# A change to a kernel

A Trainium2 kernel in Tile. Each change is traced through the code before it is run; then its result is given, and at the end why.

## The inputs

From the reference program:

~~~python
D_MODEL = 1024
BATCH = 1
SEQ = 512
DEPTH = 2
N_EVEN = (DEPTH + 1) // 2
N_ODD = DEPTH // 2
RMS_EPS = 1e-6
A_HEADS = 8
A_KV_HEADS = 2
A_HEAD_DIM = 64
A_WINDOW = 128
B_HEADS = 4
B_KEY_DIM = 64
B_VAL_DIM = 128
B_GATE_RANK = 16
B_GATE_TAU = 16.0
B_CHUNK = 64
C_HEADS = 8
C_HEAD_DIM = 128
C_BLOCK = 256
C_TOPK = 3
C_ROW_BLOCK = 128
REL_BUCKETS = 32
REL_MAX_DIST = 128
REL_HEADS = 8
MOE_GROUPS = 4
MOE_EXPERTS_PER_GROUP = 8
MOE_EXPERTS = MOE_GROUPS * MOE_EXPERTS_PER_GROUP
MOE_TOPK = 2
MOE_HIDDEN = 512
MOE_ROW_BLOCK = 128
EVEN_SPLITS = (A_HEADS * A_HEAD_DIM, A_KV_HEADS * A_HEAD_DIM, A_KV_HEADS * A_HEAD_DIM,
               B_HEADS * B_KEY_DIM, B_HEADS * B_KEY_DIM, B_HEADS * B_VAL_DIM,
               B_HEADS * B_VAL_DIM, B_GATE_RANK)
EVEN_IN = sum(EVEN_SPLITS)
EVEN_MIX = A_HEADS * A_HEAD_DIM + B_HEADS * B_VAL_DIM
ODD_MIX = C_HEADS * C_HEAD_DIM
kernel_name = 'hybrid_swa_gla_moba_hmoe_block'
_drawn_inputs = setup_inputs
def setup_inputs(seed: int = 0) -> dict:
    key = jax.random.key(seed)
    ks = iter(jax.random.split(key, 32))
    D = D_MODEL
    def nrm(shape, s):
        return jax.random.normal(next(ks), shape, jnp.float32) * s
    return {
        'x': nrm((BATCH, SEQ, D), 1.0),
        'c': nrm((BATCH, D), 1.0),
        'rel_bias': nrm((REL_BUCKETS, REL_HEADS), 0.5),
        'ada_w': nrm((DEPTH, D, 6 * D), 0.5 * D ** -0.5),
        'ada_b': nrm((DEPTH, 6 * D), 0.02),
        'norm1_w': 1.0 + nrm((DEPTH, D), 0.05),
        'norm2_w': 1.0 + nrm((DEPTH, D), 0.05),
        'even_w_in': nrm((N_EVEN, D, EVEN_IN), D ** -0.5),
        'even_w_out': nrm((N_EVEN, EVEN_MIX, D), EVEN_MIX ** -0.5),
        'a_q_norm': 1.0 + nrm((N_EVEN, A_HEAD_DIM), 0.05),
        'a_k_norm': 1.0 + nrm((N_EVEN, A_HEAD_DIM), 0.05),
        'a_sinks': nrm((N_EVEN, A_HEADS), 0.5),
        'b_gate_up': nrm((N_EVEN, B_GATE_RANK, B_HEADS * B_KEY_DIM), B_GATE_RANK ** -0.5),
        'b_gate_bias': nrm((N_EVEN, B_HEADS * B_KEY_DIM), 0.1),
        'b_out_norm': 1.0 + nrm((N_EVEN, B_VAL_DIM), 0.05),
        'odd_w_in': nrm((N_ODD, D, 3 * ODD_MIX), D ** -0.5),
        'odd_w_out': nrm((N_ODD, ODD_MIX, D), ODD_MIX ** -0.5),
        'c_q_norm': 1.0 + nrm((N_ODD, C_HEAD_DIM), 0.05),
        'c_k_norm': 1.0 + nrm((N_ODD, C_HEAD_DIM), 0.05),
        'moe_w_group': nrm((DEPTH, D, MOE_GROUPS), D ** -0.5),
        'moe_b_group': nrm((DEPTH, MOE_GROUPS), 0.01),
        'moe_w_expert': nrm((DEPTH, D, MOE_EXPERTS), D ** -0.5),
        'moe_b_expert': nrm((DEPTH, MOE_EXPERTS), 0.01),
        'moe_w1': nrm((DEPTH, MOE_EXPERTS, D, MOE_HIDDEN), D ** -0.5),
        'moe_w3': nrm((DEPTH, MOE_EXPERTS, D, MOE_HIDDEN), D ** -0.5),
        'moe_w2': nrm((DEPTH, MOE_EXPERTS, MOE_HIDDEN, D), MOE_HIDDEN ** -0.5),
    }
def setup_inputs(seed=0):
    import zlib
    import numpy as np
    out = dict(_drawn_inputs(seed))
    spreads = {}
    factors = {'a_q_norm': 8.0,
     'a_k_norm': 7.074,
     'a_sinks': 46.208,
     'b_gate_bias': 4.244,
     'b_out_norm': 4.119,
     'c_q_norm': 8.0,
     'c_k_norm': 8.0,
     'moe_b_group': 8.0,
     'moe_b_expert': 7.882}
    for name, (base, spread) in spreads.items():
        noise = np.random.default_rng([zlib.crc32(name.encode()), seed]).standard_normal(out[name].shape)
        drawn = base * np.exp(spread * noise) if base else spread * noise
        out[name] = jnp.asarray(drawn.astype(out[name].dtype))
    for name, factor in factors.items():
        out[name] = (out[name] * factor).astype(out[name].dtype)
    return out
~~~

## The kernel

This version passes the check below. Parts that the changes do not touch are left out, as marked.

~~~python
from contextlib import ExitStack
from collections import deque
import concourse.bass as bass
import concourse.tile as tile
from concourse import mybir
from concourse._compat import with_exitstack
F32 = mybir.dt.float32
F32R = mybir.dt.float32r
BF16 = mybir.dt.bfloat16
I32 = mybir.dt.int32
AF = mybir.ActivationFunctionType
OP = mybir.AluOpType
AX = mybir.AxisListType
DRAM = bass.MemoryType.DRAM
PSUM = bass.MemoryType.PSUM
P = 128
D = 1024
T = 512
KT = D // P
NT = T // P
E = 32
WIN = 64
HID = 512
NEG = -1.0e30
BIG = 4096.0
GSPLIT = 2
COMB_END = ((), (), (), (0, 2), (4, 6), (1, 3), (5, 7), ())
COMB = ((), (), (), (), (0, 2), (), (4, 6), ())
class Ring:
    def __init__(self, nc):
        self.nc = nc
        self.free = deque()
# ... lines 33 to 35 left out
    def add(self, tiles, kind):
        for t in tiles:
            self.free.append((t, kind))
        self.pump()
    def drop(self, kind):
        self.free = deque(f for f in self.free if f[1] != kind)
        assert all(v[1] != kind for v in self.loaded.values())
    def push(self, key, fill, kinds="AB"):
        self.pending.append((key, fill, kinds))
    def pump(self):
        while self.pending:
            key, fill, kinds = self.pending[0]
            slot = next((f for f in self.free if f[1] in kinds), None)
            if slot is None:
                return
            self.free.remove(slot)
            self.pending.popleft()
            fill(slot[0])
            self.loaded[key] = slot
    def get(self, key):
        self.pump()
        return self.loaded[key][0]
    def done(self, key):
        self.free.append(self.loaded.pop(key))
        self.pump()
@with_exitstack
def tile_hybrid_block(ctx, tc, a, out):
    nc = tc.nc
    V, S, G, PE, SP = nc.vector, nc.scalar, nc.gpsimd, nc.tensor, nc.sync
    def pool(stack, name, bufs=1, side="left", space=None):
        kw = dict(name=name, bufs=bufs)
        if space is not None:
# ... lines 68 to 77 left out
    ident, umat, slotrow, down32, below = cf[:, 0:128], cf[:, 128:256], cf[:, 256:384], cf[:, 384:416], cf[:, 416:544]
# ... lines 79 to 86 left out
    wr = cst.tile([P, KT, 36], F32, name="wr")
    br = cst.tile([P, 36], F32, name="br")
    def load_small():
        G.dma_start(sinkb, a["a_sinks"][0:1, :].broadcast_to([P, 8]))
        G.dma_start(farb, a["rel_bias"][31:32, :].broadcast_to([P, 8]))
    def load_router(l):
        S.dma_start(wr[:, :, 0:4], a["moe_w_group"][l].rearrange("(k p) g -> p k g", p=P))
        S.dma_start(wr[:, :, 4:36], a["moe_w_expert"][l].rearrange("(k p) g -> p k g", p=P))
        S.dma_start(br[:, 0:4], a["moe_b_group"][l:l + 1, :].broadcast_to([P, 4]))
        S.dma_start(br[:, 4:36], a["moe_b_expert"][l:l + 1, :].broadcast_to([P, 32]))
# ... lines 97 to 101 left out
    base = cst.tile([P, 1], F32, name="base")
# ... lines 103 to 107 left out
    ring, aring = Ring(nc), Ring(nc)
    NA, NC, NB = 3, 2, 10
    slots_c = []
    def q_ada_cols(j, c):
        def fill(t):
            SP.dma_start(t, a["ADAC"][4 * j + c])
        ring.push(("adac", j, c), fill, "CTA")
    ada = deque()
    def q_ada(l, j):
        for k in range(KT):
            def fill(t, k=k):
                SP.dma_start(t, a["ada_w"][l, 128 * k:128 * k + 128, 1024 * j:1024 * j + 1024])
            aring.push((l, j, k), fill, "C")
            ada.append((l, j, k))
    slot_of = {key: n for n, key in enumerate(_win_slots())}
    def q_cols(key, n):
        for i in range(KT * n // 2048):
            def fill(t, i=i):
                SP.dma_start(t, a["WIN"][slot_of[key, i]])
            yield (key, i), fill
    def q_wout(l):
        for i in range(4):
# ... lines 130 to 144 stand in the diff
    def plan():
        kvq = list(q_cols("kvq", 512))
        for c in range(4):
            for j in (1, 0):
                q_ada_cols(j, c)
            if c % 2 == 0:
                q_list([kvq[c // 2]])
# ... lines 152 to 164 stand in the diff
        v = sm.tile([P, n], F32, name=f"rv_{tag}")
        y = sm.tile([P, n], F32, name=f"ry_{tag}")
        t = sm.tile([P, n], F32, name=f"rt_{tag}")
        V.tensor_scalar(v, ss, inv, 1e-6, op0=OP.mult, op1=OP.add)
        S.activation(t, v, AF.Ln)
        S.activation(y, t, AF.Exp, scale=-0.5)
        V.scalar_tensor_tensor(t, y, -0.5, y, op0=OP.mult, op1=OP.mult)
        V.tensor_tensor(t, t, v, OP.mult)
        r = y if out is None else out
        V.scalar_tensor_tensor(r, t, 1.5, y, op0=OP.add, op1=OP.mult)
        return r
    acc_of, g1_of, ada_end = {}, [], deque()
# ... lines 177 to 179 left out
    def ada_cols(tmp, ps, condb, quart, j, c):
        key = ("adac", j, c)
        w = ring.get(key).rearrange("p (k c) -> p k c", k=8)
        acc = tmp.tile([P, 256], F32, name="adac", bufs=2)
# ... lines 184 to 195 left out
        ring.done(key)
# ... lines 197 to 203 left out
    def ada_finish(tmp, ps):
        while ada_end:
            lm, j = ada_end.popleft()
            acc, brow = acc_of[lm, j]
            if j in (2, 5):
                p = None
                for h in range(2):
                    hs = slice(512 * h, 512 * h + 512)
                    G.tensor_tensor(acc[0:1, hs], acc[0:1, hs], brow[h], OP.add)
# ... lines 213 to 234 left out
    def ada_step(tmp, ps, n=1):
        for _ in range(n):
# ... lines 237 to 240 left out
            w = aring.get(key)
            if k == 0:
                ada_finish(tmp, ps)
                rows = [tmp.tile([1, 512], F32, name="adarow", bufs=2) for _ in range(2 * (j in (2, 5)))]
                for h, row in enumerate(rows):
                    S.dma_start(row, a["ada_b"][lm:lm + 1, 1024 * j + 512 * h:1024 * j + 512 * h + 512])
                acc_of[lm, j] = tmp.tile([P, D], F32, name="adaacc"), rows
# ... lines 248 to 253 left out
            aring.done(key)
            if k == KT - 1:
                ada_end.append((lm, j))
        if not ada:
            ada_finish(tmp, ps)
# ... lines 259 to 263 left out
    for l in range(2):
        s1, s2 = "left", "right"
        with ExitStack() as att:
            hp = pool(att, f"hT{l}", side=s2)
            hTh = hp.tile([P, KT, T], F32R, name=f"hTh{l}")
            hTl = hp.tile([P, KT, T], F32R, name=f"hTl{l}")
            ppP = pool(att, f"ppP{l}", bufs=4, space=PSUM)
            ppA = pool(att, f"ppA{l}", bufs=4, space=PSUM)
            com = pool(att, f"com{l}", side=s2)
            sm = pool(att, f"sm{l}", bufs=4, side=s2)
            g1_of.append(com.tile([P, D], F32, name="g1"))
            def split_w(src):
                hi = com.tile([P, 512], F32R, name="whi", bufs=2)
                lo = com.tile([P, 512], F32R, name="wlo", bufs=2)
                S.copy(hi, src)
                G.tensor_tensor(lo, src, hi.bitcast(F32), OP.subtract)
                return hi, lo
            def tiles_first(first, high, low):
                for i in range(NT):
                    high(i, slice(128 * i, 128 * i + 128))
                    if not first:
                        low(i, slice(128 * i, 128 * i + 128))
                for i in range(NT * first):
                    low(i, slice(128 * i, 128 * i + 128))
            def proj_tok(key, n_ada):
                banks = [ppP.tile([P, 512], F32, name="pp") for _ in range(NT)]
                for k in range(KT):
                    hi, lo = split_w(ring.get((key, k // 4)).rearrange("p (k c) -> p k c", k=4)[:, k % 4, :])
# ... lines 292 to 296 left out
                    if k % 4 == 3:
                        ring.done((key, k // 4))
                return banks
            def proj_T(get, m, n_ada):
                bank = ppP.tile([P, 512], F32, name="pp")
                for q in range(2):
                    hi = com.tile([P, 4, 128], F32R, name="whi", bufs=2)
                    lo = com.tile([P, 4, 128], F32R, name="wlo", bufs=2)
                    src = get(q)
                    S.copy(hi[:, :, 0:m], src)
                    G.tensor_tensor(lo[:, :, 0:m], src, hi[:, :, 0:m].bitcast(F32), OP.subtract)
# ... lines 308 to 314 left out
            def head_norm(src, nh, hd, dst):
                sq = com.tile([P, 512], F32, name="sq", bufs=2)
                S.activation(sq[:, 0:nh * hd], src, AF.Square)
                st = sm.tile([P, nh], F32, name=f"st{nh}")
                V.tensor_reduce(st, sq[:, 0:nh * hd].rearrange("p (h d) -> p h d", h=nh), axis=AX.X, op=OP.add)
                r = rsqrt(sm, st, nh, 1.0 / hd, f"h{nh}")
                V.tensor_tensor(dst, src.rearrange("p (h d) -> p h d", h=nh),
                                r.unsqueeze(2).broadcast_to([P, nh, hd]), OP.mult)
# ... lines 323 to 326 left out
            if l == 0:
                per = pool(att, "per0", side=s1)
                oAh = per.tile([P, 4, T], F32R, name="oAh")
                oAl = per.tile([P, 4, T], F32R, name="oAl")
                vb = per.tile([P, NT, 512], F32, name="vb")
                kbT = per.tile([P, 2, T], F32, name="kbT")
                qbT = per.tile([P, 2, T], F32, name="qbT")
# ... lines 334 to 336 left out
            else:
                qkp = pool(att, "qk1", side=s2)
                per = pool(att, "per1", side=s1)
                qg1 = qkp.tile([P, 4, T], F32, name="qg1")
                kg1 = qkp.tile([P, 4, T], F32, name="kg1")
                oA = [per.tile([P, 4, T], F32R, name=f"o{n}") for n in ("Ah", "Al")]
                strip1 = per.tile([P, 4, 256], F32, name="strip1")
            with ExitStack() as ln:
                tmp = pool(ln, f"lnt{l}", side=s1)
                if l == 0:
                    rowsb = tmp.tile([45, P], F32, name="rowsb")
                    SP.dma_start(rowsb, a["ROWS"])
                    SP.dma_start(cf, a["CF"][:, 0:544])
                    condb = tmp.tile([P, KT, 32], F32, name="condb")
                    quart = tmp.tile([P, 1], F32, name="quart")
                    S.dma_start(quart, a["CF"][:, 544:545])
                    adabr = tmp.tile([96, P], F32, name="adabr")
                    for i in range(NT):
                        (SP, S)[i % 2].dma_start(x_t[:, i, :], a["x"][0, 128 * i:128 * i + 128, :])
                    SP.dma_start(adabr, a["ada_b"].rearrange("l (j p) -> (l j) p", p=P))
                    slots_c += [wA.tile([P, 2048], F32, name=f"wC{i}") for i in range(NC)]
                    slots_a = [wA.tile([P, 2048], F32, name=f"wA{i}") for i in range(NA)]
                    ring.add(slots_c, "C")
                    ring.add([tmp.tile([P, 2048], F32, name=f"wT{i}") for i in range(2)], "T")
                    ring.add(slots_a, "A")
                    relb = tmp.tile([33, 8], F32, name="relb")
                    V.memset(relb, 1.0)
                    G.dma_start(relb[0:32, :], a["rel_bias"])
                    G.dma_start(wab, a["WAB"])
# ... lines 366 to 370 left out
                    S.activation(e8, cols[:, 0:8], AF.Exp, scale=-1.0)
# ... lines 372 to 374 left out
                    V.tensor_copy(condb, cond.unsqueeze(2).broadcast_to([P, KT, 32]))
# ... lines 376 to 381 left out
                xn = tmp.tile([P, NT, D], F32, name="xn")
                for i in range(NT):
                    S.activation(xn[:, i, :], x_t[:, i, :], AF.Square, accum_out=ss[:, i:i + 1])
                with tc.high_priority():
                    r = rsqrt(sm, ss, NT, 1.0 / D, "ln")
                    for h in range(2):
                        hs = slice(512 * h, 512 * h + 512)
                        for i in range(NT):
                            if i % 2:
                                S.activation(xn[:, i, hs], x_t[:, i, hs], AF.Identity, scale=r[:, i:i + 1])
# ... lines 392 to 394 left out
                for k in range(KT):
                    if l == 0 and k % 2 == 0:
                        ada_cols(tmp, ppA, condb, quart, 1, k // 2)
                        ada_cols(tmp, ppA, condb, quart, 0, k // 2)
                    p = transpose_to(ppA, [xn[:, i, 128 * k:128 * k + 128] for i in range(NT)])
                    t = tmp.tile([P, T], F32, name="ht", bufs=2)
                    S.activation(hTh[:, k, :], p, AF.Identity, scale=sc[:, k:k + 1], bias=sh[:, k:k + 1])
                    if l == 0:
                        S.activation(t, p, AF.Identity, scale=sc[:, k:k + 1], bias=sh[:, k:k + 1])
                    else:
                        V.tensor_scalar(t, p, sc[:, k:k + 1], sh[:, k:k + 1], op0=OP.mult, op1=OP.add)
                    (G if k % 2 or l == 0 else V).tensor_tensor(hTl[:, k, :], t, hTh[:, k, :].bitcast(F32), OP.subtract)
                if l == 0:
                    for h in range(2):
                        hs = slice(384 * h, 384 * h + 384)
                        cb = com.tile([33, 512], F32, name="raw", bufs=2)
                        G.dma_start(cb[:, 0:384], a["CB"][:, hs])
# ... lines 412 to 417 left out
            if l == 0:
                load_router(0)
                ring.drop("C")
                ring.drop("T")
# ... lines 422 to 429 left out
            def out_a(c2, oh, ol):
                banks = [ppP.tile([P, 512], F32, name="pp") for _ in range(NT)]
                for k in range(4):
                    w = ring.get(("wo", l, k // 2)).rearrange("p (k c) -> p k c", k=2)[:, k % 2, :]
# ... lines 434 to 471 left out
            def norm2(tmp, i):
# ... lines 473 to 476 left out
                xT = []
# ... lines 478 to 491 left out
            if l == 0:
# ... lines 493 to 553 left out
                with ExitStack() as sw:
# ... lines 555 to 560 left out
                    def swa_a(g2, n):
# ... lines 562 to 581 left out
                        for kv in range(2):
                            for gg in range(2):
                                c4 = 2 * kv + gg
                                S.activation(lg[:, kv, gg, 0:nk], lg[:, kv, gg, 0:nk], AF.Exp,
                                             bias=m4[:, c4:c4 + 1], scale=1.0, accum_out=den[:, c4:c4 + 1])
# ... lines 587 to 597 left out
                    def swa_b(g2, n, lg):
                        nb = 1 if n == 0 else 2
                        pt = swp.tile([P, 2, 2, 256], F32, name="pt", bufs=2)
                        for gg in range(2):
                            p2 = transpose_to(ppA, [lg[:, kv, gg, 128 * b:128 * b + 128]
                                                    for kv in range(2) for b in range(nb)])
                            S.copy(pt[:, :, 0:nb, 128 * gg:128 * gg + 128],
                                   p2[:, 0:256 * nb].rearrange("p (v b q) -> p v b q", v=2, b=nb))
                        po = ppA.tile([P, 512], F32, name="pa")
                        for b in range(nb):
                            for kv in range(2):
                                PE.matmul(po[64 * kv:64 * kv + 64, 0:256],
                                          va[:, n - nb + 1 + b, 64 * kv:64 * kv + 64], pt[:, kv, b, :],
                                          start=(b == 0), stop=(b == nb - 1), skip_group_check=True)
                        hi = oAh[:, 2 * g2:2 * g2 + 2, 128 * n:128 * n + 128]
                        src = po[:, 0:256].rearrange("p (g q) -> p g q", g=2)
                        S.copy(hi, src)
                        V.tensor_tensor(oAl[:, 2 * g2:2 * g2 + 2, 128 * n:128 * n + 128], src, hi.bitcast(F32),
                                        OP.subtract)
                    last = None
                    for n in range(NT):
                        for g2 in range(2):
                            lg = swa_a(g2, n)
                            if last is not None:
                                swa_b(*last)
                            ada_step(com, ppA, 2)
                            last = (g2, n, lg)
                    swa_b(*last)
# ... lines 626 to 628 left out
                srb = gp.tile([P, 4, T], F32, name="srb")
# ... lines 630 to 634 left out
                for c in range(7):
                    i, r0 = c // 2, 64 * (c % 2)
                    p = ppA.tile([P, 512], F32, name="pa")
                    for pr in range(2):
                        for hh in range(2):
                            PE.matmul(p[64 * hh:64 * hh + 64, 128 * pr:128 * pr + 128],
                                      kd[r0:r0 + 64, i, 128 * pr + 64 * hh:128 * pr + 64 * hh + 64],
                                      vb[r0:r0 + 64, i, 256 * pr + 128 * hh:256 * pr + 128 * hh + 128],
                                      start=True, stop=True, skip_group_check=True)
                    for pr in range(2):
                        V.scalar_tensor_tensor(st[:, c + 1, pr, :], st[:, c, pr, :], dec[:, pr, c:c + 1],
                                               p[:, 128 * pr:128 * pr + 128], op0=OP.mult, op1=OP.add)
                for hh in range(4):
                    def get(q, hh=hh):
                        return ring.get(("rb", q)).rearrange("p (k c) -> p k c", k=4)[:, :, 128 * hh:128 * hh + 128]
                    b = proj_T(get, 128, 0)
                    s1t = com.tile([P, 512], F32, name="sq", bufs=2)
                    S.activation(s1t, b, AF.Exp, scale=-1.0)
                    S.activation(s1t, s1t, AF.Ln, bias=1.0, scale=1.0)
                    S.activation(s1t, s1t, AF.Exp, scale=-1.0)
                    V.scalar_tensor_tensor(srb[:, hh, :], b, cols[:, 42:43], s1t, op0=OP.mult, op1=OP.mult)
                for q in range(2):
                    ring.done(("rb", q))
                op_ = pool(glo, "oTB", side=s2)
                oBh = op_.tile([P, 4, T], F32R, name="oBh")
                oBl = op_.tile([P, 4, T], F32R, name="oBl")
                at_of, stg_of = {}, {}
                def gla_a(i):
                    ts = slice(128 * i, 128 * i + 128)
                    at = at_of[i] = gp.tile([P, 4, 128], F32, name="at", bufs=2)
                    pa2 = [ppA.tile([P, 512], F32, name="pa") for _ in range(2)]
                    for hh in range(4):
                        pr, od = hh // 2, hh % 2
                        PE.matmul(pa2[od][:, 128 * pr:128 * pr + 128], kbT[64 * od:64 * od + 64, pr, ts],
                                  qbT[64 * od:64 * od + 64, pr, ts], start=True, stop=True)
                    for od in range(2):
                        V.tensor_tensor(at[:, od::2, :], pa2[od][:, 0:256].rearrange("p (h q) -> p h q", h=2),
                                        umat.unsqueeze(1).broadcast_to([P, 2, 128]), OP.mult)
                def gla_b(i):
                    at = at_of.pop(i)
                    stg = stg_of[i] = com.tile([P, 4, 128], F32, name="stg", bufs=2)
                    for od in range(2):
                        po = ppA.tile([P, 512], F32, name="pa")
                        for pr in range(2):
                            hh, hs = 2 * pr + od, slice(128 * pr, 128 * pr + 128)
                            PE.matmul(po[:, hs], at[:, hh, :], vb[:, i, 128 * hh:128 * hh + 128],
                                      start=True, stop=False, skip_group_check=True)
                            for r in range(2):
# ... lines 683 to 685 left out
                                PE.matmul(po[64 * r:64 * r + 64, hs],
                                          qbT[64 * od:64 * od + 64, pr, 64 * c:64 * c + 64],
                                          st[64 * od:64 * od + 64, c, pr, :], start=False, stop=True,
                                          skip_group_check=True)
                        head_norm(po[:, 0:256], 2, 128, stg[:, od::2, :])
                def gla_c(i):
# ... lines 692 to 694 left out
                    ob = com.tile([P, 4, 128], F32, name="sq", bufs=2)
                    V.tensor_tensor(ob, p.rearrange("p (h t) -> p h t", h=4), srb[:, :, ts], OP.mult)
                    S.copy(oBh[:, :, ts], ob)
                    V.tensor_tensor(oBl[:, :, ts], ob, oBh[:, :, ts].bitcast(F32), OP.subtract)
# ... lines 699 to 729 left out
            else:
# ... lines 731 to 733 left out
                qg = [g0p.tile([P, 4, T], F32, name="qg0"), qg1]
                kg = [g0p.tile([P, 4, T], F32, name="kg0"), kg1]
# ... lines 736 to 758 left out
                def unit_a(g, i, hh):
# ... lines 760 to 765 left out
                    if nf:
                        m0 = sm.tile([P, 1], F32, name="m0")
                        V.tensor_tensor_reduce(lg[:, 0:nf], p[:, 0:nf], farb[:, h:h + 1].broadcast_to([P, nf]), 1.0,
# ... lines 769 to 773 left out
                    S.activation(lg[:, 0:nk], lg[:, 0:nk], AF.Exp, bias=m1, scale=1.0, accum_out=dn)
# ... lines 775 to 777 left out
                def unit_b(g, i, hh, lg):
# ... lines 779 to 782 left out
                    po = ppA.tile([P, 512], F32, name="pa")
                    for j in range(i + 1):
                        PE.matmul(po[:, 0:128], vts[g][:, j, 128 * hh:128 * hh + 128], pt[:, 128 * j:128 * j + 128],
                                  start=(j == 0), stop=(j == i))
                    ts = slice(128 * i, 128 * i + 128)
                    oh, ol = oT[g]
                    S.copy(oh[:, hh, ts], po[:, 0:128])
                    V.tensor_tensor(ol[:, hh, ts], po[:, 0:128], oh[:, hh, ts].bitcast(F32), OP.subtract)
                def units(g, i):
                    last = None
                    for hh in range(4):
                        lg = unit_a(g, i, hh)
                        if last is not None:
                            unit_b(*last)
                        last = (g, i, hh, lg)
                    unit_b(*last)
# ... lines 799 to 814 left out
                oB = [g1p.tile([P, 4, T], F32R, name=f"o{n}") for n in ("Bh", "Bl")]
# ... lines 816 to 831 left out
                out_b(1, *oB)
                out_b(0, *oB)
                norm2(l2t, 1)
                norm2(l2t, 0)
                l2s.close()
        aring.drop("C")
        ring.add(slots_c, "C")
        moe = ctx.enter_context(ExitStack())
        h2p = pool(moe, f"h2{l}", side=s2)
        h2h = h2p.tile([P, NT, D], F32R, name=f"h2h{l}")
        h2l = h2p.tile([P, NT, D], F32R, name=f"h2l{l}")
        wB = pool(moe, f"wB{l}", side=s1)
# ... lines 844 to 852 stand in the diff
            def rtile(shape, name, dt=F32):
                return rp.tile([P] + shape, dt, name=name)
            def bc(ap, n):
                return ap.unsqueeze(2).broadcast_to([P, NT, n])
            pw = ps.tile([P, 512], F32, name="busy", bufs=1)
            for _ in range(5):
                tc.keep_in_program_order(PE.matmul(pw, ones, cf[:, 0:512], start=True, stop=True))
            for i in tiles:
                S.activation(h2h[:, i, :], x_t[:, i, :], AF.Identity, scale=r2[:, i:i + 1])
                if i != tiles[3]:
                    t = rp.tile([P, D], F32, name="hx", bufs=2)
                    S.activation(t, x_t[:, i, :], AF.Identity, scale=r2[:, i:i + 1])
                    G.tensor_tensor(h2l[:, i, :], t, h2h[:, i, :].bitcast(F32), OP.subtract)
            def first_max(src, m, w, f, g):
                t, n = src.shape[1], src.shape[2]
                m, w, f = m[:, g], w[:, g, :], f[:, g]
                wide = [P, t, n]
                V.tensor_reduce(m, src, axis=AX.X, op=OP.max)
                V.tensor_tensor(w, src, m.unsqueeze(2).broadcast_to(wide), OP.is_equal)
                V.tensor_tensor(w, w, down32[:, 0:n].unsqueeze(1).broadcast_to(wide), OP.mult)
                V.tensor_reduce(f, w, axis=AX.X, op=OP.max)
                V.tensor_tensor(w, w, f.unsqueeze(2).broadcast_to(wide), OP.is_equal)
# ... lines 875 to 877 left out
            ml, mk1, mk2 = (rtile([NT, E], n) for n in ("ml", "mk1", "mk2"))
            mkb = rtile([NT, E], "mkb", BF16)
            for g in ((slice(0, 3), slice(3, 4)), (slice(1, 4), slice(0, 1)))[l]:
# ... lines 881 to 883 left out
                V.tensor_tensor(ml[:, g, :].rearrange("p t (g e) -> p t g e", g=4),
                                lgt[:, g, 4:36].rearrange("p t (g e) -> p t g e", g=4),
                                goh[:, g, :].unsqueeze(3).broadcast_to([P, nt, 4, 8]), OP.add)
                first_max(ml[:, g, :], v1, mk1, fst, g)
                V.scalar_tensor_tensor(ml[:, g, :], mk1[:, g, :], 2 * NEG, ml[:, g, :], op0=OP.mult, op1=OP.add)
                first_max(ml[:, g, :], v2, mk2, fst, g)
                V.tensor_tensor(mkb[:, g, :], mk1[:, g, :], mk2[:, g, :], OP.add)
            pr_ = ps.tile([P, NT, E], F32, name="prk")
            for i in range(NT):
                for i2_ in range(i + 1):
                    PE.matmul(pr_[:, i, :], trib if i2_ == i else onesb, mkb[:, i2_, :], start=(i2_ == 0), stop=(i2_ == i))
            pc = ps.tile([P, E], F32, name="pcn")
            for i in range(NT):
# ... lines 897 to 904 stand in the diff
            pg = rtile([NT], "pg")
            V.tensor_reduce(pg, ge, axis=AX.X, op=OP.add)
            V.reciprocal(pg, pg)
            ex = rtile([NT], "ex")
            tc.keep_in_program_order(V.tensor_tensor(ex, v2, v1, OP.subtract))
            S.activation(ex, ex, AF.Exp)
            g_1 = rtile([NT], "g_1")
            V.tensor_scalar(g_1, ex, 1.0, None, op0=OP.add)
            V.reciprocal(g_1, g_1)
# ... lines 914 to 922 stand in the diff
        def select(rdx, m, tag):
            sel = (mu if tag else mt).tile([P, NT, m], F32R, name=f"sel{tag}")
            ne = m // WIN
            V.tensor_tensor(sel.rearrange("p i (e s) -> p i e s", e=ne),
                            slotrow[:, 0:m].rearrange("p (e s) -> p e s", e=ne).unsqueeze(1).broadcast_to([P, NT, ne, WIN]),
                            rdx.unsqueeze(3).broadcast_to([P, NT, ne, WIN]), OP.is_equal)
            return sel
        def gather(sel, m, h, psn):
            cs = slice(512 * h, 512 * h + 512)
            p = ps.tile([P, 512], F32, name=psn, bufs=1)
            for i in range(NT):
                PE.matmul(p[0:m], sel[:, i, :], h2h[:, i, cs], start=(i == 0), stop=False)
                PE.matmul(p[0:m], sel[:, i, :], h2l[:, i, cs], start=False, stop=(i == NT - 1))
                yield p
        def modulate(dst, src, kk, eng):
            if eng is S:
                S.activation(dst, src, AF.Identity, scale=sc2[:, kk:kk + 1], bias=sh2[:, kk:kk + 1])
            else:
                V.tensor_scalar(dst, src, sc2[:, kk:kk + 1], sh2[:, kk:kk + 1], op0=OP.mult, op1=OP.add)
        def flip_rows(xg, xT, q):
            p = ps.tile([P, 512], F32, name="tr", bufs=2)
            for k in range(4):
                PE.transpose(p[:, 128 * k:128 * k + 128], xg[:, 512 * q + 128 * k:512 * q + 128 * k + 128], ident)
            for k in range(4):
                modulate(xT[:, 4 * q + k, :], p[:, 128 * k:128 * k + 128], 4 * q + k, (V, S)[k % 2])
        def flip_sel(sel, m, psn, nb, tag):
            p = ps.tile([P, 512], F32, name=psn, bufs=nb)
            for i in range(NT):
                PE.transpose(p[0:m, 128 * i:128 * i + 128], sel[:, i, :].bitcast(F32), ident)
            s2s = []
            for ee in range(m // WIN):
                t = (mu if tag else mt).tile([P, T], F32R, name=f"s2{tag}", bufs=1 if tag else 3)
                S.copy(t[0:64], p[64 * ee:64 * ee + 64])
# ... lines 956 to 963 stand in the diff
        def act(p, tag):
            gt = mu.tile([P, 256], F32, name=tag)
            S.activation(gt, p[:, 0:256], AF.Silu)
            V.tensor_tensor(gt, gt, p[:, 256:512], OP.mult)
            return gt
        def flip_hidden(gt, psn, nb):
            p = ps.tile([P, 512], F32, name=psn, bufs=nb)
            for c2 in range(2):
                PE.transpose(p[:, 128 * c2:128 * c2 + 128], gt[:, 128 * c2:128 * c2 + 128], ident)
            gT = mu.tile([P, 2, 128], F32, name="gT")
            S.copy(gT, p[:, 0:256].rearrange("p (c s) -> p c s", c=2))
# ... lines 975 to 986 stand in the diff
                              skip_group_check=True)
            yt = mu.tile([P, 512], F32, name="ytm")
            V.tensor_tensor(yt, py, g2r, OP.mult)
            y2 = new_y2() if y2 is None else y2
            for h in range(2):
                hs, ls = slice(64 * h, 64 * h + 64), slice(64 - 64 * h, 128 - 64 * h)
# ... lines 993 to 1008 stand in the diff
        def prep_a(pr):
            sel = select(rd[:, :, 2 * pr:2 * pr + 2], 128, "")
            part[pr] = sel
        def prep_x(pr):
# ... lines 1013 to 1021 stand in the diff
                for p in gather(sel, WIN, h, psn):
                    pass
                eng(xgo[64 * h:64 * h + 64], p[0:64])
            xTo = xg[:, 512:1024].rearrange("p (k s) -> p k s", k=KT)
            p = ps.tile([P, 512], F32, name="cmb", bufs=2)
            for k in range(4):
                PE.transpose(p[:, 128 * k:128 * k + 128], xgo[:, 128 * k:128 * k + 128], ident)
            for h in range(2):
                for k in range(4):
# ... lines 1031 to 1050 stand in the diff
            sel = part[0]
            for h in range(2):
                hs = slice(512 * h, 512 * h + 512)
                i = tiles[3]
                V.scalar_tensor_tensor(h2l[:, i, hs], x_t[:, i, hs], r2[:, i:i + 1], h2h[:, i, hs].bitcast(F32),
                                       op0=OP.mult, op1=OP.subtract)
                for p in gather(sel, 128, h, ("gat", "ov")[h]):
                    pass
                S.copy(xg[:, hs], p)
# ... lines 1060 to 1088 stand in the diff
                    it = gather(sel, 128, odd, "gat")
                    for _ in range(GSPLIT):
                        next(it)
                    gT = flip_hidden(gt, "tr", 2)
                    for pg in it:
                        pass
                    if odd:
                        S.copy(xg[:, 512:1024], pg)
                        prep_x(pr + 1)
                        for q in range(2):
                            between[q + 1].append(lambda q=q: flip_rows(xg, ready[pr + 1][0], q))
                    else:
# ... lines 1101 to 1113 stand in the diff
                combine(*pend, j, *(("cmb", 2), ("tr", 2))[j // 2 % 2], tmp={2: "xg", 5: "ytm"}.get(j))
                if l == 1:
                    i, hs = j // 2, slice(512 * (j % 2), 512 * (j % 2) + 512)
                    SP.dma_start(out[0, 128 * i:128 * i + 128, hs], x_t[:, i, hs])
        ring.drop("B")
        ring.drop("C")
        moe.close()
def _consts():
    import math
    import numpy as np
    f = np.float32
    i = np.arange(128)
# ... lines 1126 to 1164 left out
def _weights(inputs):
# ... lines 1166 to 1174 left out
    w1, w3 = (v[n].reshape(2, E, 4, 2, P, HID) for n in ("moe_w1", "moe_w3"))
    w13 = np.empty((2, E, 4, P, 2, 2, HID), np.float32)
    w13[:, :, :, :, :, 0] = w1.transpose(0, 1, 2, 4, 3, 5)
    w13[:, :, :, :, :, 1] = w3.transpose(0, 1, 2, 4, 3, 5)
    w2 = np.ascontiguousarray(v["moe_w2"].reshape(2, E, 2, 2, P, D).transpose(0, 1, 2, 4, 3, 5))
    wab = np.ascontiguousarray(w_in[0][:, 2304:2320].reshape(KT, P, 16).transpose(1, 0, 2))
    return {"WIN": win, "ADAC": adac, "WOUT": wout, "W13": w13.reshape(2, E, 4, P, 2048),
            "W2": w2.reshape(2, E, 2, P, 2048), "WAB": wab}
_INS = ['x', 'rel_bias', 'ada_w', 'ada_b', 'a_sinks', 'b_gate_up', 'b_gate_bias', 'moe_w_group', 'moe_b_group',
        'moe_w_expert', 'moe_b_expert']
def kernel(**inputs):
# ... lines 1186 to 1194 left out
    for name, v in host.items():
        arrays[f"in_{name}"] = v
        aps[name] = nc.dram_tensor(f"in_{name}", v.shape, mybir.dt.from_np(v.dtype), kind="ExternalInput").ap()
    o = nc.dram_tensor("out_0", (1, T, D), F32, kind="ExternalOutput").ap()
# ... lines 1199 to 1202 left out
~~~

## The check

Each version is built for the chip and then run in the instruction-level simulator with its race detector on. The run must end, and the outputs must be finite and agree with the reference within bounds. A version can fail by a data race, a semaphore race, a deadlock, NaN or inf, wrong values, a read of memory that it has not written, or a refusal by the build. The simulator fills memory that was never written with NaN and refuses most reads of bytes that still belong to an earlier tile. Tile gives a tile its slot at its first write; tiles of one tag take their slots in the order in which the code first writes them, while other ready work may be reordered; a deadlock over slots is found when the kernel is built.

## Change 1, to the kernel above

~~~diff
--- before.py
+++ after.py
@@ -130,15 +130,18 @@
             def fill(t, i=i):
                 SP.dma_start(t, a["WOUT"][l, i])
             ring.push(("wo", l, i), fill, "A")
+    extra_of = {}
+    def load_w(t, l, e, i):
+        if isinstance(e, int):
+            SP.dma_start(t, (a["W13"][l, e, i] if i < 4 else a["W2"][l, e, i - 4]))
+        else:
+            w = a["W13"][l, bass.ds(e, 1), i] if i < 4 else a["W2"][l, bass.ds(e, 1), i - 4]
+            SP.dma_start(t, w.rearrange("e p c -> (e p) c"))
     def q_expert(l, e):
-        for i in range(4):
+        for i in range(6):
             def fill(t, i=i):
-                SP.dma_start(t, a["W13"][l, e, i])
-            ring.push(("w13", l, e, i), fill, "ABC")
-        for i in range(2):
-            def fill(t, i=i):
-                SP.dma_start(t, a["W2"][l, e, i])
-            ring.push(("w2", l, e, i), fill, "ABC")
+                load_w(t, l, e if e < E else extra_of[l], i)
+            ring.push(("w", l, e, i), fill, "ABC")
     def q_list(items):
         for it in items:
             ring.push(it[0], it[1], "A")
@@ -152,13 +155,13 @@
         for key, n in (("kb", 256), ("qa", 512), ("vb", 512), ("rb", 512)):
             q_list(q_cols(key, n))
         q_wout(0)
-        for e in range(E):
+        for e in range(E + 1):
             q_expert(0, e)
         for g in range(2):
             for j in range(3):
                 q_list(q_cols(("o", j, g), 512))
         q_wout(1)
-        for e in range(E):
+        for e in range(E + 1):
             q_expert(1, e)
     plan()
     def rsqrt(sm, ss, n, inv, tag, out=None):
@@ -844,9 +847,11 @@
         ring.add([wB.tile([P, 2048], F32, name=f"wB{l}_{i}") for i in range(NB)], "B")
         tiles = ((0, 1, 2, 3), (3, 2, 1, 0))[l]
         mk_ = pool(moe, f"mk{l}", side=s1)
-        rd = mk_.tile([P, NT, E], F32, name="rd")
-        gd = mk_.tile([P, NT, E], F32, name="gd")
-        cnt = mk_.tile([1, E], I32, name="cnt")
+        rd = mk_.tile([P, NT, E + 2], F32, name="rd")
+        gd = mk_.tile([P, NT, E + 1], F32, name="gd")
+        cnt = mk_.tile([P, E], F32, name="cnt")
+        code = wr.rearrange("p k e -> p (k e)")[:, 0:7 * E].rearrange("p (w e) -> p w e", w=7)
+        pick = mk_.tile([1, 2], I32, name="pick")
         with ExitStack() as rt:
             rp = pool(rt, f"rt{l}", side=s1)
             ps = pool(rt, f"rtp{l}", bufs=2, space=PSUM)
@@ -897,8 +902,8 @@
                 PE.matmul(pc, onesb, mkb[:, i, :], start=(i == 0), stop=(i == NT - 1))
             md = rtile([NT, E], "md")
             V.tensor_scalar(md, mkb, BIG, -BIG, op0=OP.mult, op1=OP.add)
-            V.tensor_tensor(rd, pr_, md, OP.add)
-            V.tensor_copy(cnt, pc[0:1, :])
+            V.tensor_tensor(rd[:, :, 0:E], pr_, md, OP.add)
+            V.tensor_copy(cnt, pc)
             ge = rtile([NT, 4], "ge")
             tc.keep_in_program_order(V.tensor_tensor(ge, gl_, bc(gm, 4), OP.subtract))
             S.activation(ge, ge, AF.Exp)
@@ -914,9 +919,9 @@
             V.tensor_tensor(g_1, g_1, pg, OP.mult)
             g_2 = rtile([NT], "g_2")
             V.tensor_tensor(g_2, g_1, ex, OP.mult)
-            V.tensor_tensor(gd, mk1, bc(g_1, E), OP.mult)
+            V.tensor_tensor(gd[:, :, 0:E], mk1, bc(g_1, E), OP.mult)
             V.tensor_tensor(mk2, mk2, bc(g_2, E), OP.mult)
-            V.tensor_tensor(gd, gd, mk2, OP.add)
+            V.tensor_tensor(gd[:, :, 0:E], gd[:, :, 0:E], mk2, OP.add)
         ps = pool(moe, f"mps{l}", bufs=1, space=PSUM)
         mt = pool(moe, f"mt{l}", side=s2)
         mu = pool(moe, f"mu{l}", side=s2)
@@ -956,8 +961,8 @@
                 V.tensor_copy(t[64:128], p[64 * ee:64 * ee + 64])
                 s2s.append(t)
             return s2s
-        def stage1_k(e, p, xT, off, k):
-            w = ring.get(("w13", l, e, k // 2)).rearrange("p (k m c) -> p k m c", k=2, m=2)
+        def stage1_k(wt, p, xT, off, k):
+            w = wt(k // 2).rearrange("p (k m c) -> p k m c", k=2, m=2)
             for h in range(2):
                 PE.matmul(p[64 * h:64 * h + 64, :], xT[:, k, off:off + 64], w[:, k % 2, :, 256 * h:256 * h + 256],
                           start=(k == 0), stop=(k == KT - 1), skip_group_check=True)
@@ -975,12 +980,12 @@
             return gT
         def new_y2():
             return [mu.tile([P, 512], F32R, name="y2", bufs=3) for _ in range(2)]
-        def stage2(e, gT, psn, between={}, low=(G, V), y2=None):
+        def stage2(wt, gT, psn, between={}, low=(G, V), y2=None):
             py = ps.tile([P, 512], F32, name=psn, bufs=1)
             for kt in range(4):
                 for do in between.get(kt, ()):
                     do()
-                w = ring.get(("w2", l, e, kt // 2)).rearrange("p (k c) -> p k c", k=2)
+                w = wt(4 + kt // 2).rearrange("p (k c) -> p k c", k=2)
                 for h in range(2):
                     PE.matmul(py[64 * h:64 * h + 64, :], gT[:, kt % 2, 64 * (kt // 2):64 * (kt // 2) + 64],
                               w[:, kt % 2, 512 * h:512 * h + 512], start=(kt == 0), stop=(kt == 3),
@@ -993,16 +998,16 @@
                 S.copy(y2[h][hs], yt[hs])
                 low[h].tensor_tensor(y2[h][ls], yt[hs], y2[h][hs].bitcast(F32), OP.subtract)
             return y2
-        def combine(e, s2, y2, j, psn, nb, tmp=None):
+        def combine(gate, s2, y2, j, psn, nb, tmp=None):
             i, h = j // 2, j % 2
             p = ps.tile([P, 512], F32, name=psn, bufs=nb)
             PE.matmul(p, s2[:, 128 * i:128 * i + 128], y2[h], start=True, stop=True)
             xs = x_t[:, i, 512 * h:512 * h + 512]
             if tmp is None:
-                V.scalar_tensor_tensor(xs, p, gd[:, i, e:e + 1], xs, op0=OP.mult, op1=OP.add)
+                V.scalar_tensor_tensor(xs, p, gate(i), xs, op0=OP.mult, op1=OP.add)
             else:
                 t = xg[:, 512:1024] if tmp == "xg" else mu.tile([P, 512], F32, name=tmp)
-                S.activation(t, p, AF.Identity, scale=gd[:, i, e:e + 1])
+                S.activation(t, p, AF.Identity, scale=gate(i))
                 G.tensor_tensor(xs, xs, t, OP.add)
         ready, part = {}, {}
         xg = mt.tile([P, D], F32, name="xg")
@@ -1013,9 +1018,42 @@
             ready[pr] = [mt.tile([P, KT, 128], F32, name="xT"), None]
         def prep_s(pr):
             ready[pr][1] = flip_sel(part[pr], 128, "tr", 2, "")
-        def window(e, first, y2o):
-            rdw = mu.tile([P, NT], F32, name="rdw")
-            V.tensor_scalar(rdw, rd[:, :, e], first, None, op0=OP.subtract)
+        def find_windows():
+            for w in range(7):
+                V.tensor_scalar(code[:, w, :], cnt, float(WIN * (w + 1)), None, op0=OP.is_gt)
+                V.scalar_tensor_tensor(code[:, w, :], down32, float(32 * (6 - w)), code[:, w, :], op0=OP.add, op1=OP.mult)
+        def next_window(rdw, gw):
+            m, d = (mu.tile([P, 1], F32, name=n) for n in ("wm", "wd"))
+            t3 = mu.tile([P, 256], F32, name="gto")[:, 0:7 * E].rearrange("p (w e) -> p w e", w=7)
+            oh = mu.tile([P, E], F32, name="woh")
+            cf_ = code.rearrange("p w e -> p (w e)")
+            V.tensor_reduce(m, cf_, axis=AX.X, op=OP.max)
+            V.scalar_tensor_tensor(t3.rearrange("p w e -> p (w e)"), cf_, m, cf_, op0=OP.is_equal, op1=OP.mult)
+            V.tensor_reduce(oh, t3.rearrange("p w e -> p e w"), axis=AX.X, op=OP.max)
+            V.tensor_scalar(oh, oh, 0.0, None, op0=OP.is_gt)
+            V.scalar_tensor_tensor(cf_, cf_, m, cf_, op0=OP.is_lt, op1=OP.mult)
+            ob = oh.unsqueeze(1).broadcast_to([P, NT, E])
+            t4 = t3.rearrange("p w e -> p (w e)")[:, 0:NT * E].rearrange("p (t e) -> p t e", t=NT)
+            for src, dst in ((gd, gw), (rd, rdw)):
+                V.tensor_tensor(t4, src[:, :, 0:E], ob, OP.mult)
+                V.tensor_reduce(dst, t4, axis=AX.X, op=OP.add)
+            V.tensor_tensor(t4[:, 0, :], oh, down32, OP.mult)
+            V.tensor_reduce(d, t4[:, 0, :], axis=AX.X, op=OP.add)
+            V.tensor_tensor(m, m, d, OP.subtract)
+            V.tensor_scalar(m, m, 2.0, -7.0 * WIN, op0=OP.mult, op1=OP.add)
+            V.tensor_scalar(rdw, rdw, m, None, op0=OP.add)
+            V.tensor_scalar(d, d, -1.0, 32.0, op0=OP.mult, op1=OP.add)
+            V.tensor_scalar(d, d, 31.0, None, op0=OP.min)
+            V.tensor_copy(pick[:, 0:1], d[0:1, :])
+        def window():
+            rdw, gw = (mu.tile([P, NT], F32, name=n) for n in ("rdw", "gw"))
+            next_window(rdw, gw)
+            ev = nc.values_load(pick[0:1, 0:1], engines=(mybir.EngineType.SP,), min_val=0, max_val=E - 1)
+            for i in range(6):
+                load_w(spare[i], l, ev, i)
+            wt = lambda i: spare[i]
+            y2o = [mt.tile([P, NT, 128], F32R, name="sel").rearrange("p i s -> p (i s)"),
+                   mt.tile([P, T], F32R, name="s2", bufs=3)]
             sel = select(rdw.unsqueeze(2), WIN, "o")
             xgo = mu.tile([P, 512], F32, name="ytm")
             for h, (psn, eng) in enumerate((("ov", V.tensor_copy), ("py", S.copy))):
@@ -1031,20 +1069,13 @@
                     modulate(xTo[:, 4 * h + k, :], p[:, 128 * k + 64 * h:128 * k + 64 * h + 64], 4 * h + k, (V, S)[k % 2])
             po = ps.tile([P, 512], F32, name="ov", bufs=1)
             for k in range(KT):
-                stage1_k(e, po, xTo, 0, k)
+                stage1_k(wt, po, xTo, 0, k)
             gto = act(po, "gto")
             s2o = flip_sel(sel, WIN, "cmb", 2, "o")[0]
-            stage2(e, flip_hidden(gto, "py", 1), "py", low=(V, V), y2=y2o)
+            stage2(wt, flip_hidden(gto, "py", 1), "py", low=(V, V), y2=y2o)
             for n, j in enumerate((0, 2, 4, 6, 1, 3, 5, 7)):
-                combine(e, s2o, y2o, j, *(("cmb", 2), ("cmb", 2), ("ov", 1))[n % 3], tmp={4: "xg", 3: "ytm"}.get(j))
-        def overflow(e, cv):
-            y2o = new_y2()
-            window(e, float(WIN), y2o)
-            with tc.If(cv > 2 * WIN):
-                V.memset(base, 2.0 * WIN)
-                with tc.For_i(2, (cv + (WIN - 1)) // WIN):
-                    window(e, base, y2o)
-                    V.tensor_scalar(base, base, float(WIN), None, op0=OP.add)
+                combine(lambda i: gw[:, i:i + 1], s2o, y2o, j, *(("cmb", 2), ("cmb", 2), ("ov", 1))[n % 3],
+                        tmp={4: "xg", 3: "ytm"}.get(j))
         with tc.manual_schedule():
             prep_a(0)
             prep_x(0)
@@ -1060,29 +1091,37 @@
             for h in range(2):
                 flip_rows(xg, ready[0][0], h)
             pend = None
-            for e in range(E):
+            for e in range(E + 1):
                 pr, odd = e // 2, e % 2
                 xT, s2s = ready[pr]
-                more = 2 * pr + 2 < E
+                more, last = 2 * pr + 2 <= E, e == E
+                wt = lambda i, e=e: ring.get(("w", l, e, i))
                 if more and not odd:
                     prep_a(pr + 1)
                 p = ps.tile([P, 512], F32, name="h13", bufs=1)
                 for k in range(KT):
-                    stage1_k(e, p, xT, 64 * odd, k)
+                    stage1_k(wt, p, xT, 64 * odd, k)
                     if pend is not None:
-                        for j in (COMB if more or not odd else COMB_END)[k]:
+                        for j in (COMB_END if last else COMB)[k]:
                             combine(*pend, j, "cmb", 2)
                 gt = act(p, "gt")
                 if e == 0:
                     prep_s(0)
                     s2s = ready[0][1]
-                cv = nc.values_load(cnt[0:1, e:e + 1], min_val=0, max_val=T)
-                with tc.If(cv > WIN):
-                    overflow(e, cv)
+                if e == 2:
+                    find_windows()
+                    n_win = mu.tile([P, 1], F32, name="n_win")
+                    t3 = mu.tile([P, 256], F32, name="gto")[:, 0:7 * E].rearrange("p (w e) -> p w e", w=7)
+                    V.tensor_scalar(t3, code, 0.0, None, op0=OP.is_gt)
+                    V.tensor_reduce(n_win, t3.rearrange("p w e -> p (w e)"), axis=AX.X, op=OP.add)
+                    V.tensor_copy(pick[:, 1:2], n_win[0:1, :])
+                    V.memset(rd[:, :, E + 1], -BIG)
+                    next_window(rd[:, :, E], gd[:, :, E])
+                    extra_of[l] = nc.values_load(pick[0:1, 0:1], engines=(mybir.EngineType.SP,), min_val=0, max_val=E - 1)
                 for i in range(4):
-                    ring.done(("w13", l, e, i))
+                    ring.done(("w", l, e, i))
                 between = {1: [], 2: [], 3: []}
-                if pend is not None and (more or not odd):
+                if pend is not None and not last:
                     between = {kt: [lambda j=j, pd=pend: combine(*pd, j, "cmb", 2) for j in ((), (1, 3), (), (5, 7))[kt]] for kt in (1, 2, 3)}
                 if more:
                     sel = part[pr + 1]
@@ -1101,13 +1140,18 @@
                         V.tensor_copy(xg[:, 0:512], pg)
                 else:
                     gT = flip_hidden(gt, "tr", 2)
-                y2 = stage2(e, gT, "py", between, (G, V) if more or not odd else (V, V))
+                y2 = stage2(wt, gT, "py", between, (V, V) if last else (G, V))
                 if more and odd:
                     prep_s(pr + 1)
                     part.pop(pr + 1)
-                for i in range(2):
-                    ring.done(("w2", l, e, i))
-                pend = (e, s2s[odd], y2)
+                for i in range(4, 6):
+                    ring.done(("w", l, e, i))
+                pend = (lambda i, e=e: gd[:, i, e:e + 1], s2s[odd], y2)
+            nv = nc.values_load(pick[0:1, 1:2], min_val=0, max_val=15)
+            spare = [t for t, kind in ring.free if kind == "B"][:6]
+            with tc.If(nv > 1):
+                with tc.For_i(1, nv):
+                    window()
             if l == 0:
                 S.preload_act_table_set("natural_log_exp_and_others")
             for j in range(8):
~~~

### Trace

1. The hunks, in order.
- `load_w` and `extra_of` are new, and `q_expert` pushes six keys `("w", l, e, i)`.
- `plan` queues E+1 = 33 experts per layer.
- `rd` becomes [P,4,34], `gd` [P,4,33] and `cnt` [P,32] F32. `code` is a 224-element view of `wr`. `pick` is [1,2] I32.
- The routing writes are narrowed to `0:E`, and `cnt` copies all of `pc`.
- `stage1_k` and `stage2` take a weight getter, and `combine` takes a gate getter.
- `find_windows`, `next_window` and `window()` replace `overflow`. `window()` uses mt tags `sel` and `s2`, and mu tags `gto`, `wm`, `wd`, `woh`, `rdw` and `gw`.
- The expert loop runs 0..32, with window finding at e=2. A `For_i(1, nv)` follows it.

2. Is `extra_of[l]` set before a fill reads it? The slots are NA+NC+NB = 15, each expert takes 6, and pump goes in key order. When the register load of e=2 is traced, at most experts 2, 3 and part of 4 are loaded. Key (l,32,0) is popped about two experts before 32. `extra_of[l] = nc.values_load(...)` is traced at e=2, before that expert's `ring.done`, so the lookup closes. In layer 1, `q_expert(1, e)` sits behind the "o" and "wo" items, so the same count holds.

3. Is the register load able to block SP for ever? SP waits for `pick`, which is written by Vector after `act(p)` of e=2. That needs the W13 tiles of expert 2, whose DMAs were issued earlier on SP. The wait ends.

4. Shapes of the dynamic load: `a["W13"][l, bass.ds(e, 1), i]` is [1,128,2048], and `(e p) c` gives [128,2048], equal to the slot. The value is bounded 0..31, the last being `E - 1`. It is a plain copy on SP, which is HWDGE, with no cast.

5. `code` is 7*32 = 224 elements of the 8*36 = 288 in `wr`. `find_windows` writes every `code[:, w, :]` before it is read, so nothing unwritten is touched. Could the overwrite destroy router weights still needed? Layer 0's logits exist before the MoE part, since `lgt` is already used in routing. Layer 1 needs `load_router(1)` after e=2 of layer 0. Its call is in left-out lines and is not guessed at. The printed MoE part holds no such call between routing and the loop.

6. The codes by number. `down32` is 32-e, as the conversion `-1.0, 32.0` back to an index requires. An entry is (32-e) + 32(6-w) if cnt > 64(w+1), else 0. Window w=0, e=0 gives 224, w=0, e=31 gives 193, w=1, e=0 gives 192, and w=6, e=31 gives 1. All are distinct and at least 1. `is_equal` with mult leaves one entry, and `oh` is one-hot. `is_lt` with mult clears that entry. These are small integers, exact in fp32.

7. The offset: d = 32-e and m-d = 32(6-w). Times 2 minus 448 gives -64(w+1). Rank 64 in w=0 becomes 0, as the old `first = WIN` did. For w=6 the shift is -448, which suits counts up to 512.

8. Suppose there is no window: m=0 and `oh` = 0 (0 > 0 is false). The sums over `rd` and `gd` are 0, and `rdw` = -448 matches no slot. d=0 becomes 32, and `min` makes it 31, a legal expert. The gates are 0, so expert 32 adds zero times a finite value.

9. Is column 33 of `rd` written? `prep_a(16)` reads `rd[:, :, 32:34]` at e=30 (2*15+2 <= 32). Column 32 is the destination of `next_window`, and column 33 comes from `V.memset(rd[:, :, E + 1], -BIG)`. Both precede it at e=2. `gd[:, :, 32]` is written there too.

10. Loop edges. At e=31, `more` is true and odd, so `prep_x(16)` and `prep_s(16)` run. At e=32, pr=16 and even; `more` is 34 <= 32, false. `COMB_END` applies expert 31's eight pieces 0,2,4,6,1,3,5,7 once each, and `between` is empty because `not last` fails. For e=31, `COMB` gives 0,2,4,6 and `between` gives 1,3,5,7. Expert 32's pieces come from the final `for j in range(8)`. Nothing is counted twice.

11. Count of windows: one is taken at e=2, and `For_i(1, nv)` takes nv-1. Does nv exceed 15? Each extra window consumes 64 assignments beyond a first of at least 65 in its expert, and there are 1024 in all. So n_win <= 15, as in 15 experts with 65 each. `max_val=15` holds. `n_win` is counted before the first clear, so it includes window one.

12. Do slots in `window()` collide with `pend`? The pending pair is s2 tile 32 and the two newest y2 tiles. s2 has 3 bufs, 34 tiles were made, and the window's is tile 34. Tile 31's combine ran in e=32's k loop, and tile 33 is never read. Tile 32's slot is untouched. `sel` has one buffer, whose last reader was `flip_sel(part[16])` at e=31. The window takes no y2 tile. A loop body is traced once, so no further rotation occurs.

13. y2 itself: expert 32 takes tiles 64 and 65, and tile 65 needs tile 62 of expert 31. All of 31's combines are traced before this `stage2`, so no slot cycle forms.

14. Does `gto` clash? In `next_window` t3 is last read by the `t4[:, 0, :]` reduction. `act(po, "gto")` comes later. At e=2 the count's t3 is finished before `next_window` allocates another. `t4` uses 128 of its 224 elements.

15. `spare`: after expert 32, all `done` calls have run. The pending head in layer 0 is an "A" item, so no B slot is taken. Ten B tiles are free, six are chosen, and `ring.drop("B")` finds none loaded. Inside the loop SP rewrites them. The matmuls of the former trip are behind the back-edge barrier, and the first trip's old readers are tracked by tile accesses.

16. PSUM in the window: `ov`, `py` and `cmb` are existing tags, so 1+1+1+2+2+1 (h13, gat, ov and py one each, cmb and tr two each) stays 8 banks. The body's `xTo` in `xg[:, 512:1024]` is read by `stage1_k` before combine j=4 writes there. The pending combines use that area only afterwards.

17. Operands: the new arithmetic is Vector on SBUF, except `V.tensor_copy(cnt, pc)`, with one PSUM input. Pointer scalars are [P,1] F32. `pick` is I32, written from exact integers on partition 0. Its column 1 is never rewritten after e=2, so `nv` is valid.

18. Removed: `overflow` with its `base` updates and the per-expert count loads. No other printed line reads `base`. Space growth is a few hundred bytes, and a total cannot be formed.

19. Weighing. No printed line yields a fault. The riskiest new access is `code` over `wr`, closed within the layer by the writes of `find_windows`, with layer 1's reload unseen. Next is the s2 slot beside `pend`, closed by `bufs=3` and the completed combines. The forecast is a pass, with small residual risk from the unseen reload and from space.

Verdict before the run: it passes the check (chance of passing: 77 in 100).

### Result

The version passed the check. It also gave the right result on a Trainium2 chip.

## Why change 1 passed

A near version deadlocked:

~~~text
DeadlockException: Deadlock detected!
Tile y2_6151 (needed by I-6099, BassTileConditionalBlock from kernel.py::1151) is waiting for a slot of tag 'y2' (without tag= or offset=, a tile's tag is its name) of pool 'mu0' (bufs=3); only 2 of that tag's slots are held (by y2_6077, y2_6078), but this control-flow block can't start until as many are free as its body uses.
If the tiles on a line above must be live at the same time, raise bufs= for their tag or give some of them another tag.
  line 1242, in kernel: with tile.TileContext(nc) as tc:
~~~

From that version to this one:

~~~diff
--- before.py
+++ after.py
@@ -1053,5 +1053,6 @@
                 load_w(spare[i], l, ev, i)
             wt = lambda i: spare[i]
-            y2o = new_y2()
+            y2o = [mt.tile([P, NT, 128], F32R, name="sel").rearrange("p i s -> p (i s)"),
+                   mt.tile([P, T], F32R, name="s2", bufs=3)]
             sel = select(rdw.unsqueeze(2), WIN, "o")
             xgo = mu.tile([P, 512], F32, name="ytm")
~~~

The easiest place to break is the storage for the window's expert result, because `window()` runs while the last expert is still pending. `pend` holds `s2s[odd]` and the two tiles of `y2`, and the final `for j in range(8)` reads them after the `tc.If(nv > 1)` block. Tag `y2` has `bufs=3`, so one slot is free. The near version's `y2o = new_y2()` asks for two inside the block. The message says only two slots are held, "but this control-flow block can't start until as many are free as its body uses". The holders cannot release before the block ends, since their readers follow it.

The passing version takes `mt.tile([P, NT, 128], F32R, name="sel")` and `mt.tile([P, T], F32R, name="s2", bufs=3)` instead. `sel` was last read by `prep_s(16)` at e=31. Of 34 earlier `s2` tiles only 32 is read after the block: tile 31's combines ran during e=32, and tile 33 is never read, so tile 34 finds a free slot. Each tag needs one slot, and at least one is free. The selection inside the window uses other tags, `selo` and `s2o` in `mu`. The rule comes from the message. The old `overflow` also called `new_y2()`, but it stood in the expert loop after the `COMB` pieces, a different position.

The trace in hindsight. Step 12 decided it: it placed the pending tiles against the window's `sel` and `s2` slots and noted that the window takes no `y2` tile. It did not spell out that two `y2` tiles would not fit beside the two pending ones. Step 13 covered the other `y2` turn. Recounted: 34 `s2` tiles; codes 224, 193, 192 and 1; at most 15 windows, since 16 need 1025 of 1024 assignments; eight PSUM banks. Steps 5 and 18 rested on the left-out router reload and on a space total that could not be formed. The build and the right result settle both for these inputs. The run on the chip is separate evidence from the simulator pass.

To carry over. When work moves into an If or loop block, count for each tag the slots held by tiles that are read after the block. The tag must have as many slots free beside them as the block's body uses for its other tiles.
